# A change to a kernel

A Trainium2 kernel in raw Bass. Each change is traced through the code before it is run; then its result is given, and at the end why.

## The inputs

From the reference program:

~~~python
D_MODEL = 1024
BATCH = 1
SEQ = 512
DEPTH = 1
DA_HEADS = 8
DA_HEAD_DIM = 64
DA_V_DIM = 2 * DA_HEAD_DIM
DA_QK_W = DA_HEADS * 2 * DA_HEAD_DIM
DA_V_W = DA_HEADS * DA_V_DIM
Q_BLOCK = 128
DIL_PAIRS = ((128, 1), (512, 4), (2048, 16))
DIL_HEADS_PER_GROUP = 4
DIL_HEADS = DIL_HEADS_PER_GROUP * len(DIL_PAIRS)
DIL_HEAD_DIM = 64
DIL_W = DIL_HEADS * DIL_HEAD_DIM
DIL_OUT_W = DIL_HEADS_PER_GROUP * DIL_HEAD_DIM
N_BRANCH = 2
IN_COLS = 2 * DA_QK_W + DA_V_W + 3 * DIL_W + N_BRANCH * D_MODEL
ROPE_THETA = 500000.0
ROT_DIM = 16
D_FF = 2816
EPS = 1e-6
NEG = -1e30
DEPTH_2 = 2
N_EVEN = (DEPTH_2 + 1) // 2
N_ODD = DEPTH_2 // 2
ROPE_THETA_2 = 10000.0
BLOCK = 128
A_HEADS = 8
A_KV_HEADS = 2
A_GROUP = A_HEADS // A_KV_HEADS
A_HEAD_DIM = D_MODEL // 16
A_WINDOW = 128
A_WIDTH = A_HEADS * A_HEAD_DIM
A_KV_WIDTH = A_KV_HEADS * A_HEAD_DIM
B_WIDTH = D_MODEL // 2
POOL_WINDOWS = (2, 4, 8, 16)
B_GROUPS = len(POOL_WINDOWS)
B_GROUP_DIM = B_WIDTH // B_GROUPS
C_HEADS = 8
def setup_inputs(seed=0):
    out = dict(first_inputs(seed))
    for name, value in second_inputs(seed + 1).items():
        if name != "x":
            out[name + "_2"] = value
    return out
def setup_inputs(seed=0):
    import zlib
    import numpy as np
    out = dict(_drawn_inputs(seed))
    spreads = {}
    factors = {'g_post_ffn2': 3.168,
     'e_norm_mix_2': 6.667,
     'e_sink_2': 8.0,
     'e_pool_scale_2': 7.427,
     'o_norm_mix_2': 3.296,
     'o_g_cq_2': 21.602,
     'o_g_ckv_2': 59.238,
     'o_conv_b_2': 51.587,
     'o_lru_ba_2': 200.0,
     'o_lru_bx_2': 200.0,
     'norm_mlp_2': 9.907,
     'final_norm_2': 23.114}
    for name, (base, spread) in spreads.items():
        noise = np.random.default_rng([zlib.crc32(name.encode()), seed]).standard_normal(out[name].shape)
        drawn = base * np.exp(spread * noise) if base else spread * noise
        out[name] = __import__('jax').numpy.asarray(drawn.astype(out[name].dtype))
    for name, factor in factors.items():
        out[name] = (out[name] * factor).astype(out[name].dtype)
    return out
~~~

## The kernel

This version passes the check below. Parts that the changes do not touch are left out, as marked.

~~~python
import concourse.bass as bass
from concourse import mybir
from contextlib import ExitStack
import numpy as np
S = 512
D = 1024
FF1 = 2816
FF2 = 4096
EPS = 1e-6
NEG = -1e30
COLS = ["g_pre_ffn1:8", "g_post_ffn1:8", "g_pre_mix:8", "g_post_mix:8", "g_pre_ffn2:8", "g_post_ffn2:8",
        "g_subln:1", "e_norm:8", "pool_scale:4", "o_norm:8", "g_cq:2", "g_ckv:1", "conv_w:16", "conv_b:4",
# ... lines 13 to 31 left out
    plan = []
    def add(key, mat, k0, kts, c0, w):
        plan.append((key, mat, k0, kts, c0, w))
    def col(tag, mat, n, kt=8, k_from=0):
# ... lines 36 to 38 left out
        for half in range(2):
# ... lines 40 to 79 left out
    for half in (1, 0):
# ... lines 81 to 83 left out
        for half in range(2):
# ... lines 85 to 121 left out
        self.i, self.free, self.was = i, (), ()
class Ring:
    def __init__(self, slots, free=()):
# ... lines 125 to 129 left out
        return all(s.free is None for s in self.slots)
    def take(self):
        n = len(self.slots)
        for _ in range(n):
            s = self.slots[self.i % n]
            self.i += 1
            if s.free is not None:
                s.was, s.free = s.free, None
                return s
        raise AssertionError("every buffer is in use")
class Tile:
    def __init__(self, slot, x, m, k0):
        self.slot, self.bank, self.was, self.x, self.m, self.k0, self.end = slot, slot.i, slot.was, x, m, k0, None
    def freed(self, *events):
        self.slot.free = events
def work_order():
    plan = stream_plan()
    CH = head_chunks(plan)
    steps = []
    def put(*a):
        steps.append(a)
    bank = [Slot(i) for i in range(8)]
    G, SB, TB, MB = Ring(bank[0:6]), Ring(bank[2:6]), Ring(bank[6:7]), Ring(bank[7:8])
    T, FT, SSR, SMR = Ring(range(4)), Ring(range(2)), Ring(range(1)), Ring(range(8))
    def share_banks(n):
        G.slots = bank[0:n]
    def out_banks(n):
        SB.slots = bank[2:6] if n == 1 else bank[3:5]
        MB.slots = bank[7:8] if n == 1 else [bank[5], bank[7]]
    def pair_banks(some):
        SB.slots = bank[3:5] if some else bank[2:6]
        TB.slots = [bank[6], bank[7]] if some else bank[6:7]
        MB.slots = bank[5:6] if some else bank[7:8]
    state = {"split": 0}
    closed = set()
    NW = 4
    def split_while(limit):
        while state["split"] < min(limit, len(plan)):
            c = state["split"]
            if c >= NW and c - NW not in closed:
                return
            put("split", c)
            state["split"] += 1
    def split_free():
        split_while(len(plan))
    def opened(key):
        c = CH[key]
        split_while(c + NW)
        assert state["split"] > c, key
        return c
    def feat(keys, x, ring=None, m=128, k_from=0):
        t = Tile((ring or G).take(), x, m, k_from)
        k = k_from
        for ci, key in enumerate(keys):
            c = opened(key)
            kts = plan[c][3]
            last = ci == len(keys) - 1
            if kts > 4:
                put("mm", t, c, 0, 4, k, last)
                yield
                put("mm", t, c, 4, kts, k + 4, last)
            else:
                put("mm", t, c, 0, kts, k, last)
            k += kts
            closed.add(c)
            t.end = ("used", c)
            yield
        return t
    def run(gen):
        while True:
            try:
                next(gen)
            except StopIteration as s:
                return s.value
    def norm_tile(slot_ring):
        return slot_ring.take()
    class Scale:
        def __init__(self):
            self.stage, self.half, self.norm = 2, 0, None
        def begin(self, norm):
            assert self.stage == 2
            self.next, self.stage = norm, 0
        def step(self):
            if self.stage == 0:
# ... lines 214 to 227 stand in the diff
    R = Scale()
    open_sums = {}
    class Sum:
        def __init__(self, norm, ring=None):
            s = (ring or SSR).take()
            self.norm, self.slot, self.first, self.waiting, self.tok = norm, s, True, None, s.was
            self.where = ("ssb" if ring is None else "lt", s.i)
# ... lines 235 to 248 left out
        def late(self):
            if self.waiting:
                q, at, tok = self.waiting
                self.waiting = None
                key = (self.norm, self.j)
                put("sumsq", key, self.where, at, (*tok, *self.tok))
                self.tok = (("ss", key),)
                q.free = (("ss", key),)
        def add(self, src, *after, ring=None, where="tmps"):
            self.late()
            self.square(src, *after, ring=ring, where=where)
        def terms(self):
            out = [(self.where, self.tok)]
            if self.waiting:
                out.append((self.waiting[1], self.waiting[2]))
            return out
    def sums_taken(norm):
        s = open_sums[norm]
# ... lines 267 to 303 stand in the diff
        ts = [Tile(G.take(), x, 128, 0) for _ in keys]
        cs = [opened(key) for key in keys]
        for t, c in zip(ts, cs):
            t.end = ("used", c)
        def one(n, k):
            put("mm", ts[n], cs[n], k, k + 1, k, True)
            if k == 7:
                closed.add(cs[n])
        some = len(keys) // 2
        for ks, ns in (((0, 1, 2), range(some)), ((0, 1, 2), range(some, len(keys))), ((3, 4, 5), range(len(keys)))):
# ... lines 314 to 316 left out
        for n in range(len(keys)):
            one(n, 6)
# ... lines 319 to 325 stand in the diff
        q, u = T.take(), T.take()
        put("gate", s, f, tg.bank, tu.bank, q.i, u.i, tg.end, tu.end, (*q.was, *u.was), afree)
        tg.freed(("g_scaled", (s, f)))
        tu.freed(("u_scaled", (s, f)))
        u.free = (("gated", (s, f)),)
        q.free = (("v_lo", (s, f)),)
    def ffn(s, tag, nxt, natural, afree, yfree, extra):
        end = None
        after = [None] * 8
        sy = None
        for half in range(2):
            f = 0
            if half == 0:
                g0, u0, g1, u1 = side_by_side(("h", s), *[(tag + c + "0", n, 0) for n in range(2) for c in "gu"])
# ... lines 340 to 343 left out
            while f < 11:
                tg = run(feat([(tag + f"g{half}", half * 11 + f, 0)], ("h", s)))
                tu = run(feat([(tag + f"u{half}", half * 11 + f, 0)], ("h", s)))
# ... lines 347 to 350 left out
            if half:
# ... lines 352 to 357 stand in the diff
                    after[n] = (("y0", (s, n)),)
                else:
                    t.freed(("y1", (s, n)))
                    after[n] = (("y1", (s, n)),)
                    sy.add(("y", s, n), ("y1", (s, n)))
                end = t.end
            afree = (end,)
        post_norm(s, ("y", s), after, nxt, hfree, natural)
        return end
    def residual(nxt, x, keys, hfree, k_from=0):
# ... lines 368 to 380 stand in the diff
        ang, kq = FT.take(), FT.take()
# ... lines 382 to 395 left out
        for _ in range(n):
# ... lines 397 to 403 left out
        while key not in done:
# ... lines 405 to 407 left out
    late = []
# ... lines 409 to 476 left out
    sx = Sum(("h", 0))
    for j in range(8):
        sx.add(("x", 0, j), *x_at[j])
    R.begin(("h", 0))
    end = ffn(0, "f1", 1, False, (), (), rotary())
    guard = (end, *x_at[7])
# ... lines 483 to 504 stand in the diff
    def rope(kind, key, t, after, pool=True):
# ... lines 506 to 508 left out
        r.free = s.free = ((name, key),)
        t.freed(("shuffled", key))
# ... lines 511 to 517 left out
        for kk in range(0, 8, 2):
# ... lines 519 to 551 left out
        r.free = es[1].free = (("soft", ("diff", u)),)
# ... lines 553 to 559 left out
        et.free = (("out", ("diff", u)),)
# ... lines 561 to 571 left out
        tb.free = (("oa_lo", h),)
        o.free = (("sub_turn", h),)
# ... lines 574 to 600 left out
    SB.slots, TB.slots = bank[2:6], bank[6:7]
# ... lines 602 to 617 left out
        r.free = (("soft", ("dil", u)),)
# ... lines 619 to 625 left out
        et.free = (("out", ("dil", u)),)
# ... lines 627 to 630 left out
    last, owed = None, 0.0
    for unit in [dil_unit(p, i) for p in range(2) for i in range(4)] + [None]:
# ... lines 633 to 638 left out
        last = unit
    fill(10 ** 6)
    share_banks(6)
    SB.slots, TB.slots = bank[2:6], bank[6:7]
    a_end = (("out", ("dil", (1, 3))), ("p_lo", ("od", 1)), ("p_hi", ("od", 1)))
    for n in range(8):
# ... lines 645 to 656 left out
        t.freed(("pb_gated", n))
        s2.free = (("merged", n),)
# ... lines 659 to 661 left out
    sy = Sum(("y", 1))
# ... lines 663 to 668 stand in the diff
        after.append((("y_wo", n),))
    end = t.end
    post_norm(1, ("y", 1), after, 2, (end, h_end))
    end = ffn(2, "f2", 3, True, (end,), (*x_at[7],), iter(()))
    guard = (end, *x_at[7])
# ... lines 674 to 717 left out
    tk, tv, t0, t1 = side_by_side(("h", 3), ("ek", 0, 0), ("ev", 0, 0), ("eq", 0, 0), ("eq", 1, 0))
# ... lines 719 to 734 left out
    v.free = (("ev_turn", 0),)
    tb.free = (("ve", 3),)
# ... lines 737 to 751 left out
        r.free = (("soft_act", ("even", u)),)
        yield
        et = ET2.take()
        for _ in turn("even", u, es, 2 * m, et, (("soft_act", ("even", u)),)):
# ... lines 756 to 761 left out
        et.free = (("out", ("even", u)),)
# ... lines 763 to 772 left out
    def mlp(l, s, end, nxt):
        afree = (end, *x_at[7])
        def square(t, f):
            q = T.take()
            put("relu", s, f, t.bank, q.i, (t.end, *q.was), afree)
            t.freed(("relu", (s, f)))
            q.free = (("v_lo", (s, f)),)
        for half in range(2):
# ... lines 781 to 790 stand in the diff
                f += 1
            h_end = t.end
            x = ("v", s, half * 16)
            if half == 0:
                for n in range(8):
                    t = run(feat([(f"m{l}d0", n, k0) for k0, _ in groups(16)], x))
# ... lines 797 to 808 left out
    SB.slots, MB.slots, G.slots = bank[3:5], bank[5:6], [*bank[0:3], bank[7]]
# ... lines 810 to 829 left out
    b.free = (("lat_var", 1),)
    for sq, _ in lat:
        sq.free = (("lat_sums", 0),)
# ... lines 833 to 838 left out
    for n, (_, q) in enumerate(lat):
        put("lat_out", n, bs[n // 2].i, q.i)
        put("parts", ("cn", n), ("tmps", q.i), (("lat_out", n),), guard)
        q.free = (("p_lo", ("cn", n)),)
    for which, b in enumerate(bs):
        b.free = (("lat_out", 1 + which),)
# ... lines 845 to 848 left out
        for kk in range(0, 8, 2):
# ... lines 850 to 916 left out
        xc.free = (("lru_ix", (tl, 1)),)
# ... lines 918 to 935 left out
        h0.free = h1.free = xg.free = (("gelu_out", tl),)
        yield
        put("parts", ("cat", 5, 4 + tl), ("lt", q.i), (("gelu_out", tl),), guard)
        q.free = (("p_lo", ("cat", 5, 4 + tl)),)
# ... lines 940 to 946 left out
    for tt in range(4):
        g = G.take()
        put("uv", tt, c, g.i, g.was, guard)
        g.free = (("vo", tt),)
# ... lines 951 to 979 left out
        b.free = (("exp", ("odd", u)),)
# ... lines 981 to 990 left out
        et.free = (("out", ("odd", u)),)
        r.free = (("o_in", u),)
# ... lines 993 to 1000 left out
        o.free = (("odd_back", p),)
        tb.free = (("p_hi", ("cat", 5, p)), ("p_lo", ("cat", 5, p)))
# ... lines 1003 to 1044 left out
        for _ in old:
# ... lines 1046 to 1052 left out
    out_banks(1)
    end_h = ("used", CH[("xg", 3, 0)])
# ... lines 1055 to 1062 stand in the diff
    def __init__(self, sem):
        self.sem, self.n, self.at = sem, 0, {}
    def up(self, key):
        self.n += 1
        if Mark.counting:
            assert key not in self.at, key
            self.at[key] = self.n
        assert self.at[key] == self.n, key
        return self.sem, 1
    def now(self):
        return self.sem, self.n
# ... lines 1074 to 1078 left out
    def up(self):
        self.n += 1
        return self.sem, 1
    def now(self):
        return self.sem, self.n
class Waits:
    def __init__(self, engine):
        self.engine, self.seen = engine, {}
    def wait_ge(self, sem, n):
        if self.seen.get(id(sem), 0) < n:
            self.seen[id(sem)] = n
            self.engine.wait_ge(sem, n)
class Dry:
    def then_inc(self, sem, n):
        return self
    def wait_ge(self, sem, n):
        pass
# ... lines 1096 to 1099 left out
def program(nc, t):
    f32, f32r, i32 = mybir.dt.float32, mybir.dt.float32r, mybir.dt.int32
    A = mybir.AluOpType
    F = mybir.ActivationFunctionType
    AX = mybir.AxisListType
    MUL, ADD, SUB, MAX, MIN = A.mult, A.add, A.subtract, A.max, A.min
    places, ncols = col_places()
    plan, steps, open_sums = work_order()
# ... lines 1108 to 1112 left out
    with ctx:
# ... lines 1114 to 1116 left out
        def mark(name):
            marks[name] = Mark(ctx.enter_context(nc.semaphore("s_" + name)))
            return marks[name]
# ... lines 1120 to 1122 left out
        ya = sb("ya", [128, 8, S])
# ... lines 1124 to 1131 left out
        rb = sb("rb", [128, S])
        rc = sb("rc", [128, S])
        rs = sb("rs", [128, S])
        ident = sb("ident", [128, 128])
        ones = sb("ones", [128, 128])
        sm = sb("sm", [128, 64])
# ... lines 1138 to 1142 left out
        bank = ctx.enter_context(nc.psum_tensor("bank", [128, 8, 512], f32))
        banks = [bank[:, i, :] for i in range(8)]
# ... lines 1145 to 1212 left out
        def C(name, j=0, n=1):
            a = places[name][0] + j
            return cols[:, a:a + n]
# ... lines 1216 to 1228 left out
        def col_of(place):
            return rcs[:, 4 * place[1]:4 * place[1] + 4] if place[0] == "col" else SM(place[1], 4, 4)
        ld = {n: ctx.enter_context(nc.semaphore("s_ld_" + n))
              for n in ("cols", "ident", "pos", "m0", "m12", "c2", "s2", "mw", "icnt", "c3", "s3")}
# ... lines 1233 to 1235 left out
        hi, lo, used = mark("hi"), mark("lo"), mark("used")
        h_hi, h_lo = mark("h_hi"), mark("h_lo")
# ... lines 1238 to 1252 stand in the diff
        score, masked, maxed, exp, soft = mark("score"), mark("masked"), mark("maxed"), mark("exp"), mark("soft")
# ... lines 1254 to 1276 left out
        chain = Chain(ctx.enter_context(nc.semaphore("s_dve_chain")))
# ... lines 1278 to 1310 left out
        for _, _, _, kts, _, w in plan:
# ... lines 1312 to 1334 left out
        def tmps_add(s, j, q, natural):
            if not natural:
                return xa[:, j, :], xa[:, j, :], tmps[:, q, :]
            return (ya[:, j, :].rearrange("q (p r) -> q r p", r=4), tmps[:, q, :].rearrange("q (r p) -> q r p", r=4),
                    xa[:, j, :].rearrange("q (r p) -> q r p", r=4))
        SH8 = [i + 8 if i < 8 else i - 8 if i < 16 else i for i in range(32)]
        SH16 = [(i + 16) % 32 for i in range(32)]
        def sync(sp):
            w = Waits(sp)
            def fetch(c):
                L, i, _ = chunk(c)
# ... lines 1346 to 1351 left out
            for k, *a in steps:
# ... lines 1353 to 1361 left out
                elif k == "rotary" and a[0] == 0:
                    sp.dma_start(rc[:, :].bitcast(i32), t["pos"].partition_broadcast(128)).then_inc(ld["pos"], 16)
# ... lines 1364 to 1375 left out
                elif k == "odd_in":
                    for e in a[0]:
                        w.wait_ge(*at(e))
                    sp.dma_start(rc[64:96, :], t["c3"]).then_inc(ld["c3"], 16)
# ... lines 1380 to 1386 stand in the diff
            w = Waits(pe)
# ... lines 1388 to 1393 stand in the diff
                    kts, cw = plan[c][3], plan[c][5]
                    out = banks[tile.bank][0:tile.m, :]
                    _, _, i = chunk(c)
                    for kk in range(k0, k1):
                        xh, xl, ev_h, ev_l = operand_of(tile.x, k)
                        sh, sl = whi[i][:, kk * cw:kk * cw + cw], wlo[i][:, kk * cw:kk * cw + cw]
                        if plan[c][0][0] == "ukn":
                            sh, sl = whi[i][:, 0:128], wlo[i][:, 0:128]
                        first = k == tile.k0
# ... lines 1403 to 1412 left out
                        if end:
                            p.then_inc(*used.up(c))
                        k += 1
                elif k == "mm1":
                    tile, c, kk, k, last = a
                    out = banks[tile.bank][:, :]
                    _, _, i = chunk(c)
# ... lines 1420 to 1427 left out
                    w.wait_ge(*lo[c])
# ... lines 1429 to 1447 stand in the diff
                            w.wait_ge(*ev_l)
# ... lines 1449 to 1472 stand in the diff
                    for i in range(4):
# ... lines 1474 to 1479 stand in the diff
                    waits(was)
                    pe.matmul(banks[b][:, 0:2], ones[:, :], SM(7, 0, 2), start=True, stop=True).then_inc(*lam_mm.up(0))
# ... lines 1482 to 1618 left out
                elif k == "uv":
                    tt, c, b, was, guard = a
                    _, _, i = chunk(c)
# ... lines 1622 to 1631 left out
        def scalar(act):
            w = Waits(act)
            def waits(events):
                for e in events:
                    w.wait_ge(*load_of(e))
            for k, *a in steps:
                if k == "split":
# ... lines 1639 to 1641 left out
                    if c >= NW:
                        w.wait_ge(*used[c - NW])
                    act.activation(whi[j][:, 0:L], wraw[i][:, 0:L], F.Copy).then_inc(*hi.up(c))
# ... lines 1645 to 1647 left out
                elif k == "operand":
                    s, j, after = a
                    waits(after)
                    act.activation(hhi[:, j, :], X(s)[:, j, :], F.Copy, scale=gain(s, j)).then_inc(*h_hi.up((s, j)))
# ... lines 1652 to 1654 left out
                    act.activation(buf(where), buf(src), F.Square).then_inc(*sq.up(key))
                elif k == "rb":
# ... lines 1657 to 1662 stand in the diff
                    act.activation(tmps[:, q, :], tmps[:, q, :], F.Silu).then_inc(*silu.up((s, f)))
                    w.wait_ge(*gated[s, f])
                    waits(afree)
                    act.activation(ahl[s][0][:, f % 11, :], tmps[:, q, :], F.Copy).then_inc(*v_hi.up((s, f)))
                elif k == "down":
                    s, half, n, b, end, yfree = a
                    if half == 0:
                        w.wait_ge(*at(end))
                        waits(yfree)
                        act.activation(ya[:, n, :], banks[b][:, :], F.Copy).then_inc(*y0.up((s, n)))
                elif k == "relu":
# ... lines 1674 to 1678 left out
                    act.activation(ahl[s][0][:, f % 16, :], tmps[:, q, :], F.Copy).then_inc(*v_hi.up((s, f)))
# ... lines 1680 to 1689 left out
                elif k == "tm_out":
                    tag, n, tt, b, end, cw, c0, norm, half, guard = a
                    if tt % 2:
# ... lines 1693 to 1696 left out
                        act.activation(dst[:, tt, c0:c0 + cw], banks[b][:, 0:cw], F.Copy,
                                       scale=rcs[:, 4 * half + tt:4 * half + tt + 1]).then_inc(*tm_act.up((tag, n, tt)))
# ... lines 1699 to 1857 left out
                elif k == "lru_tanh":
                    tl, gs, ths, was = a
                    for dr in range(2):
# ... lines 1861 to 1863 left out
                        act.activation(buf(("lt", ths[dr])), buf(("lt", gs[2 * dr])), F.Tanh,
                                       scale=DC(40 + 4 * dr + tl)).then_inc(*lru_tanh.up((tl, dr)))
                elif k == "lru_exp":
                    tl, dr, r, q, was = a
                    w.wait_ge(*lru_tanh[tl, dr])
                    act.activation(buf(("lt", r)), buf(("lt", r)), F.Exp,
                                   scale=DC(32 + 4 * dr + tl)).then_inc(*lru_exp.up((tl, dr)))
# ... lines 1871 to 1883 left out
                elif k == "gelu_tanh":
                    tl, q = a
                    w.wait_ge(*gelu_arg[tl])
                    act.activation(buf(("lt", q)), buf(("lt", q)), F.Tanh,
                                   scale=float(np.sqrt(2 / np.pi) * 0.044715)).then_inc(*gelu_th.up(tl))
        def vector(dve):
            w = Waits(dve)
            def waits(events):
                for e in events:
                    w.wait_ge(*load_of(e))
# ... lines 1894 to 1897 left out
            c3 = float(np.float32(TWO_PI - c1 - c2))
# ... lines 1899 to 1907 stand in the diff
                    w.wait_ge(*chain.now())
                    dve.scalar_tensor_tensor(u, u, -0.5, v, MUL, MUL).then_inc(*chain.up())
                    w.wait_ge(*chain.now())
                    p = dve.scalar_tensor_tensor(r, u, 1.5, r, ADD, MUL)
# ... lines 1912 to 1914 left out
            for k, *a in steps:
                if k == "init":
# ... lines 1917 to 1919 left out
                    dve.tensor_scalar(DC(16), C("g_subln"), 1.0 - 0.2, None, MUL).then_inc(*dcols_set.up(0))
# ... lines 1921 to 1938 left out
                elif k == "rstd":
# ... lines 1940 to 1946 left out
                    dve.tensor_scalar(v, banks[b][:, 0:4], 1.0 / n, EPS, MUL, ADD).then_inc(*var.up(norm))
                    w.wait_ge(*var[norm])
                    root(r, v, u).then_inc(*rstd.up(norm))
                elif k == "sub_root":
# ... lines 1951 to 1957 left out
                    dve.scalar_tensor_tensor(v, HC(h, "sq"), 1.0 / 128, u, MUL, ADD).then_inc(*chain.up())
                    w.wait_ge(*chain.now())
                    root(r, v, u).then_inc(*sub_root.up(h))
                elif k == "post":
                    s, j, b, q, after = a
                    w.wait_ge(*dcols_set[0])
                    waits(after)
# ... lines 1965 to 1975 stand in the diff
                    w.wait_ge(*at(ge))
                    waits(was)
                    dve.tensor_tensor(tmps[:, q, :], banks[gb][:, :], rb[:, :], MUL).then_inc(*g_scaled.up((s, f)))
                    w.wait_ge(*at(ue))
                    dve.tensor_tensor(tmps[:, u, :], banks[ub][:, :], rb[:, :], MUL).then_inc(*u_scaled.up((s, f)))
# ... lines 1981 to 1983 left out
                elif k == "down":
                    s, half, n, b, end, yfree = a
                    if half == 1:
                        w.wait_ge(*at(end))
                        w.wait_ge(*y0[s, n])
                        dve.tensor_tensor(ya[:, n, :], ya[:, n, :], banks[b][:, :], ADD).then_inc(*y1.up((s, n)))
                elif k == "resid":
                    nxt, n, b, after = a
# ... lines 1992 to 2294 left out
                elif k == "gelu_in":
                    tl, b, where, after = a
                    w.wait_ge(*rbm["h", 5])
                    waits(after)
                    dve.tensor_tensor(buf(where), banks[b][:, :], rb[:, :], MUL).then_inc(*xg_scaled.up(tl))
                elif k == "gelu_arg":
                    tl, xg, q = a
                    qv = buf(("lt", q))
                    w.wait_ge(*gelu_sq[tl])
                    dve.scalar_tensor_tensor(qv, qv, 1.0 / 0.044715, buf(xg), ADD, MUL).then_inc(*gelu_arg.up(tl))
                elif k == "gelu_mul":
                    tl, xg, q = a
                    w.wait_ge(*gelu_th[tl])
                    dve.scalar_tensor_tensor(buf(("lt", q)), buf(("lt", q)), 1.0, buf(xg), ADD, MUL).then_inc(*chain.up())
                elif k == "gelu_out":
                    tl, h0, q = a
                    w.wait_ge(*chain.now())
                    w.wait_ge(*lru_sum[tl])
# ... lines 2313 to 2322 stand in the diff
                for e in events:
                    w.wait_ge(*load_of(e))
            for k, *a in steps:
                if k == "init":
                    pool.memset(ones[:, :], 1.0).then_inc(*ones_set.up(0))
                    before = ones_set
                elif k == "gate":
                    s, f, gb, ub, q, u, ge, ue, was, afree = a
                    w.wait_ge(*silu[s, f])
                    w.wait_ge(*u_scaled[s, f])
# ... lines 2333 to 2346 stand in the diff
                        dst, rows, _, tab = rope_of(kind)
# ... lines 2348 to 2353 left out
                        w.wait_ge(*before.now())
                        pool.tensor_tensor(s, s, rs[rows, :], MUL).then_inc(*rope_sin.up(key))
                        before = rope_sin
# ... lines 2357 to 2359 left out
                        w.wait_ge(*before.now())
                        pool.tensor_tensor(dst, r, s, ADD).then_inc(*roped.up(key))
                        before = roped
                elif k == "merge":
                    n, b, s2, where, after, a_end = a
                    w.wait_ge(*pb_gated[n])
                    w.wait_ge(*pa_gated[n])
# ... lines 2367 to 2372 stand in the diff
                    pool.memset(up[0][:, :], 0.0)
                    pool.memset(up[1][:, :], 0.0)
                    pool.memset(up[2][:, :], 0.0).then_inc(*up_zero.up(0))
                    before = up_zero
                elif k == "window":
# ... lines 2378 to 2382 left out
                    w.wait_ge(*before.now())
                    pool.tensor_tensor(tmps[:, q, :], up[cur][:, 16:528], icnt[:, g, :], MUL).then_inc(*w_cnt.up(g))
                    before = w_cnt
                    w.wait_ge(*w_cnt[g])
                    w.wait_ge(*before.now())
                    pool.tensor_tensor(tmps[:, q, :], tmps[:, q, :], up[0][:, 16:528], SUB).then_inc(*w_sub.up(g))
                    before = w_sub
                elif k == "odd_in":
# ... lines 2391 to 2393 left out
                    before = xrp_zero
                elif k == "lru_in":
                    tl, gs, xc = a
                    for dr in range(2):
# ... lines 2398 to 2402 left out
                        before = lru_ix
# ... lines 2404 to 2410 left out
        for engine in (sync, tensor, scalar, vector, gpsimd):
# ... lines 2412 to 2414 left out
        chain.n = 0
# ... lines 2416 to 2443 left out
    tt = np.arange(S)
# ... lines 2445 to 2506 left out
    plan = stream_plan()
    stream = np.empty(sum(128 * kts * n for _, _, _, kts, _, n in plan), f)
    at = 0
    for _, mat, k0, kts, c0, n in plan:
# ... lines 2511 to 2515 left out
    def put(name, vecs):
        a, n = places[name]
        flat = np.asarray(vecs).reshape(n, 128).T
        cols[:, a:a + n] = flat
# ... lines 2520 to 2555 left out
~~~

## The check

Each version is built for the chip and then run in the instruction-level simulator with its race detector on. The run must end, and the outputs must be finite and agree with the reference within bounds. A version can fail by a data race, a semaphore race, a deadlock, NaN or inf, wrong values, a read of memory that it has not written, or a refusal by the build. The simulator fills memory that was never written with NaN and refuses most reads of bytes that still belong to an earlier tile.

## Change 1, to the kernel above

~~~diff
--- before.py
+++ after.py
@@ -214,14 +214,14 @@
                 self.norm = self.next
                 self.half ^= 1
                 b, q = MB.take(), SMR.take()
-                put("sums", self.norm, b.i, b.was)
+                put("sums", self.norm, b.i, b.was, None)
                 put("rstd", self.norm, b.i, q.i, q.was, ("col", self.half), D)
                 sums_taken(self.norm)
                 b.free = (("var", self.norm),)
                 q.free = (("rstd", self.norm),)
             elif self.stage == 1:
                 b = MB.take()
-                put("spread", self.norm, b.i, b.was, ("col", self.half))
+                put("spread", self.norm, b.i, b.was, ("col", self.half), None)
                 put("rb", self.norm, b.i)
                 b.free = (("rb", self.norm),)
             self.stage = min(self.stage + 1, 2)
@@ -267,37 +267,40 @@
         s.slot.free = (("sums", norm),)
         if s.waiting:
             s.waiting[0].free = (("sums", norm),)
-    def rstd_spread(norm, n, ring=None):
-        ring = ring or MB
-        b, q = ring.take(), SMR.take()
-        put("sums", norm, b.i, b.was)
+    def rstd_spread(norm, n):
+        b, q, spare = MB.take(), SMR.take(), TB.take()
+        put("sums", norm, b.i, (*b.was, *spare.was), spare.i)
         put("rstd", norm, b.i, q.i, q.was, ("sm", q.i), n)
         sums_taken(norm)
         b.free = (("var", norm),)
-        b = ring.take()
-        put("spread", norm, b.i, b.was, ("sm", q.i))
-        q.free = (("spread", norm),)
+        b = MB.take()
+        put("spread", norm, b.i, b.was, ("sm", q.i), spare.i if norm[0] == "y" else None)
+        q.free, spare.free = (("spread", norm),), ()
+        b.col = ("sm", q.i)
         return b
     x_at = {}
     def operand(s, j, free):
         put("operand", s, j, (*x_at[j], *free))
     def post_norm(s, norm, after, nxt, hfree, natural=False):
         b = rstd_spread(norm, D)
+        split_while(state["split"] + 1)
         sx = Sum(("h", nxt))
         for j in range(9):
             if j < 8:
                 q = T.take()
                 put("post", s, j, b.i, q.i, (("spread", norm), *after[j], *q.was))
-                who = "x_dve" if j == 0 else "x_pool"
-                put("post_add", s, j, q.i, natural, who, (("post", (s, j)), *x_at[j]))
-                q.free = ((who, (nxt, j)),)
-                x_at[j] = ((who, (nxt, j)),)
             if j > 0:
                 operand(nxt, j - 1, hfree)
+            if j < 8:
+                put("post_add", s, j, q.i, natural, (("post", (s, j)), *x_at[j]))
+                q.free = (("x_dve", (nxt, j)),)
+                x_at[j] = (("x_dve", (nxt, j)),)
+            if j > 0:
                 sx.late()
                 sx.square(("x", nxt, j - 1), *x_at[j - 1])
             if j == 2:
                 split_free()
+        sx.late()
         b.free = (("post", (s, 7)),)
         R.begin(("h", nxt))
     def side_by_side(x, *keys):
@@ -319,7 +322,7 @@
             one(n, 7)
             if n < len(keys) - 1:
                 split_free()
-            if n == 0:
+            if n == 1:
                 R.step()
         return ts
     def gate(s, f, tg, tu, afree):
@@ -352,6 +355,8 @@
                 sy = Sum(("y", s))
             for n in range(8):
                 t = run(feat([(tag + f"d{half}", n, k0) for k0, _ in groups(11)], ("v", s, half * 11)))
+                if sy:
+                    sy.late()
                 put("down", s, half, n, t.bank, t.end, yfree)
                 if half == 0:
                     t.freed(("y0", (s, n)))
@@ -368,13 +373,17 @@
         sx = Sum(("h", nxt))
         for n in range(8):
             t = run(feat(keys(n), x, k_from=k_from))
+            sx.late()
             put("resid", nxt, n, t.bank, (t.end, *x_at[n]))
             t.freed(("x_dve", (nxt, n)))
             x_at[n] = (("x_dve", (nxt, n)),)
             if nxt < 7:
                 operand(nxt, n, hfree)
             sx.add(("x", nxt, n), ("x_dve", (nxt, n)))
+            if nxt == 7:
+                put("final_in", n)
         if nxt < 7:
+            sx.late()
             R.begin(("h", nxt))
         return t.end
     def rotary():
@@ -483,22 +492,26 @@
     QK = Ring(range(8), guard)
     EB = Ring(range(6), guard)
     put("mix_masks", guard)
-    def token_major(tag, n, nch, w, c0, gd):
-        ts = [Tile(G.take(), ("h", 1), 128, 0) for _ in range(4)]
-        for c in range(nch):
-            ci = opened((tag, n, c))
-            put("tm", ts, ci, plan[ci][3] * c, c == 0, c == nch - 1, w)
-            closed.add(ci)
-            if c > 1:
+    def token_major(tag, n, nch, w, c0, gd, some=4):
+        for t0 in range(0, 4, some):
+            ts = [Tile(G.take(), ("h", 1), 128, 0) for _ in range(some)]
+            for c in range(nch):
+                ci = opened((tag, n, c))
+                put("tm", ts, ci, plan[ci][3] * c, c == nch - 1, w, t0)
+                if t0 + some == 4:
+                    closed.add(ci)
+                if c == 0 and R.stage == 1:
+                    R.step()
+            if R.stage == 0:
                 R.step()
-        for tt in range(4):
-            while R.stage < 2:
-                R.step()
-            put("tm_out", tag, n, tt, ts[tt].bank, ("used", ci), w, c0, R.norm, R.half, gd)
-            ts[tt].freed(("tm_act" if tt % 2 else "tm_dve", (tag, n, tt)))
+            for i, t in enumerate(ts):
+                tt = t0 + i
+                put("tm_out", tag, n, tt, t.bank, ("used", ci) if t0 + some == 4 else ("tm_part", ci), w, c0, R.norm,
+                    R.half, gd)
+                t.freed(("tm_act" if tt % 2 else "tm_dve", (tag, n, tt)))
     x7 = x_at[7]
     token_major("va", 0, 4, 512, 0, x7)
-    token_major("va", 1, 4, 512, 512, x7)
+    token_major("va", 1, 4, 512, 512, x7, 2)
     while R.stage < 2:
         R.step()
     put("scale_tables", 1, (("rot", 0), ("rot_act", 6)))
@@ -663,6 +676,7 @@
     after = []
     for n in range(8):
         t = run(feat([("wo", n, 0)], ("mg",)))
+        sy.late()
         put("wo_out", n, t.bank, (t.end, *a_end))
         sy.add(("y", 1, n), ("y_wo", n))
         t.freed(("y_wo", n))
@@ -781,10 +795,11 @@
             f = 0
             if half == 0:
                 ts = side_by_side(("h", s), *[(f"m{l}u0", n, 0) for n in range(3)])
+                ts.append(run(feat([(f"m{l}u0", 3, 0)], ("h", s))))
                 R.step()
                 for f, t in enumerate(ts):
                     square(t, f)
-                f = 3
+                f = 4
             while f < 16:
                 t = run(feat([(f"m{l}u{half}", half * 16 + f, 0)], ("h", s)))
                 square(t, half * 16 + f)
@@ -1055,8 +1070,10 @@
     end = residual(6, ("cat", 5), lambda n: [("oo", n, 0)], (end_h,), 3)
     mlp(1, 6, end, 7)
     b = rstd_spread(("h", 7), D)
-    for j in range(8):
-        put("final", j, b.i, (("spread", ("h", 7)), *x_at[j]))
+    second = G.take()
+    put("final_spread", second.i, second.was, b.col)
+    for j in (0, 1, 6, 2, 3, 7, 4, 5):
+        put("final", j, b.i)
     assert len(closed) == len(plan)
     return plan, steps, open_sums
 class Mark:
@@ -1238,15 +1255,17 @@
         sq, ss = mark("sq"), mark("ss")
         sums, spread = mark("sums"), mark("spread")
         var, rstd, rbm = mark("var"), mark("rstd"), mark("rb")
-        x_dve, x_pool, x_in = mark("x_dve"), mark("x_pool"), mark("x_in")
+        x_dve, x_in = mark("x_dve"), mark("x_in")
         ones_set, dcols_set = mark("ones_set"), mark("dcols_set")
-        post, final = mark("post"), mark("final")
+        post, final, final_pool, final_in = mark("post"), mark("final"), mark("final_pool"), mark("final_in")
+        final_spread = mark("final_spread")
         g_scaled, u_scaled, silu, gated = mark("g_scaled"), mark("u_scaled"), mark("silu"), mark("gated")
         v_hi, v_lo = mark("v_hi"), mark("v_lo")
         y0, y1, y_wo = mark("y0"), mark("y1"), mark("y_wo")
         relu, relu_sq = mark("relu"), mark("relu_sq")
         rot_sin, rot, lam_exp, lam_in, lam_mm, lam = (mark("rot_sin"), mark("rot"), mark("lam_exp"), mark("lam_in"),
                                                       mark("lam_mm"), mark("lam"))
+        tm_part = mark("tm_part")
         tm_act, tm_dve, tables = mark("tm_act"), mark("tm_dve"), mark("tables")
         shuffled, rope_cos, rope_sin = mark("shuffled"), mark("rope_cos"), mark("rope_sin")
         roped, roped_v = mark("roped"), mark("roped_v")
@@ -1380,7 +1399,7 @@
                     sp.dma_start(rs[64:96, :], t["s3"]).then_inc(ld["s3"], 16)
                 elif k == "final":
                     j = a[0]
-                    w.wait_ge(*final[j])
+                    w.wait_ge(*(final[j] if j < 6 else final_pool[j]))
                     sp.dma_start(t["out"][:, j, :], ya[:, j, :]).then_inc(s_out, 16)
             w.wait_ge(s_out, 128)
         def tensor(pe):
@@ -1388,6 +1407,9 @@
             def waits(events):
                 for e in events:
                     w.wait_ge(*at(e))
+            def keep_busy(b, n):
+                for _ in range(n if b is not None else 0):
+                    pe.matmul(banks[b][:, 0:128], ones[:, :], ident[:, :], start=True, stop=True)
             for k, *a in steps:
                 if k == "mm":
                     tile, c, k0, k1, k, last = a
@@ -1429,19 +1451,20 @@
                     p = pe.matmul(out, sl, xh, start=False, stop=True)
                     p.then_inc(*marks[tile.end[0]].up(tile.end[1]))
                 elif k == "tm":
-                    tiles, c, k, first, last, cw = a
+                    tiles, c, k, last, cw, t0 = a
                     _, _, i = chunk(c)
                     kts = plan[c][3]
                     for kk in range(kts):
-                        for tt in range(4):
+                        for n, tile in enumerate(tiles):
+                            tt = t0 + n
                             xh, xl, ev_h, ev_l = operand_of(("h", 1), k)
                             xh, xl = xh[:, tt * 128:tt * 128 + 128], xl[:, tt * 128:tt * 128 + 128]
                             sh, sl = whi[i][:, kk * cw:kk * cw + cw], wlo[i][:, kk * cw:kk * cw + cw]
-                            out = banks[tiles[tt].bank][:, 0:cw]
+                            out = banks[tile.bank][:, 0:cw]
                             w.wait_ge(*hi[c])
                             w.wait_ge(*ev_h)
                             if k == 0:
-                                waits(tiles[tt].was)
+                                waits(tile.was)
                             pe.matmul(out, xh, sh, start=k == 0, stop=False)
                             w.wait_ge(*lo[c])
                             pe.matmul(out, xh, sl, start=False, stop=False)
@@ -1449,24 +1472,29 @@
                             p = pe.matmul(out, xl, sh, start=False, stop=last and kk == kts - 1)
                             if kk == kts - 1 and tt == 3:
                                 p.then_inc(*used.up(c))
+                            elif last and kk == kts - 1 and n == len(tiles) - 1:
+                                p.then_inc(*tm_part.up(c))
                         k += 1
                 elif k == "init":
                     w.wait_ge(ld["ident"], 16)
                     w.wait_ge(*ones_set[0])
                     pe.matmul(banks[0][0:1, 0:1], ident[:, 0:1], ones[:, 0:1], start=True, stop=True)
                 elif k == "sums":
-                    norm, b, was = a
+                    norm, b, was, busy = a
                     terms = open_sums[norm].terms()
                     w.wait_ge(*ones_set[0])
                     waits(was)
                     for n, (where, tok) in enumerate(terms):
+                        if n == len(terms) - 1:
+                            keep_busy(busy, 3)
                         waits(tok)
                         for i in range(4):
                             p = pe.matmul(banks[b][:, i:i + 1], buf(where)[:, i * 128:i * 128 + 128], ones[:, 0:1],
                                           start=n == 0 and i == 0, stop=n == len(terms) - 1 and i == 3)
                     p.then_inc(*sums.up(norm))
+                    keep_busy(busy, 7)
                 elif k == "spread":
-                    norm, b, was, col = a
+                    norm, b, was, col, busy = a
                     w.wait_ge(*rstd[norm])
                     waits(was)
                     r = col_of(col)
@@ -1474,6 +1502,16 @@
                         p = pe.matmul(banks[b][:, i * 128:i * 128 + 128], r[:, i:i + 1].to_broadcast([128, 128]),
                                       ident[:, :], start=True, stop=True)
                     p.then_inc(*spread.up(norm))
+                    keep_busy(busy, 9)
+                elif k == "final_spread":
+                    b, was, col = a
+                    waits(was)
+                    r = col_of(col)
+                    w.wait_ge(*rstd["h", 7])
+                    for i in range(4):
+                        p = pe.matmul(banks[b][:, i * 128:i * 128 + 128], r[:, i:i + 1].to_broadcast([128, 128]),
+                                      ident[:, :], start=True, stop=True)
+                    p.then_inc(*final_spread.up(0))
                 elif k == "lambda":
                     b, was = a
                     w.wait_ge(*lam_in[0])
@@ -1657,6 +1695,13 @@
                     norm, b = a
                     w.wait_ge(*spread[norm])
                     act.activation(rb[:, :], banks[b][:, :], F.Copy).then_inc(*rbm.up(norm))
+                elif k == "final_spread":
+                    b, was, col = a
+                    w.wait_ge(*final_spread[0])
+                    act.activation(rb[:, :], banks[b][:, :], F.Copy).then_inc(*rbm.up(("h", 7)))
+                elif k == "final_in":
+                    n, = a
+                    act.activation(ya[:, n, :], ya[:, n, :], F.Copy, scale=C("final", n)).then_inc(*final_in.up(n))
                 elif k == "gate":
                     s, f, gb, ub, q, u, ge, ue, was, afree = a
                     w.wait_ge(*g_scaled[s, f])
@@ -1899,9 +1944,7 @@
             ang, kq = ftmps[:, 0, :], ftmps[:, 1, :]
             last_norm = None
             def root(r, v, u):
-                dve.tensor_scalar(r.bitcast(i32), v.bitcast(i32), 1, None, A.arith_shift_right).then_inc(*chain.up())
-                w.wait_ge(*chain.now())
-                dve.tensor_scalar(r.bitcast(i32), r.bitcast(i32), -1.0, 1597463007.0, MUL, ADD).then_inc(*chain.up())
+                dve.tensor_scalar(r.bitcast(i32), v.bitcast(i32), -0.5, 1597463007.0, MUL, ADD).then_inc(*chain.up())
                 for it in range(3):
                     w.wait_ge(*chain.now())
                     dve.tensor_tensor(u, r, r, MUL).then_inc(*chain.up())
@@ -1965,11 +2008,10 @@
                     dve.scalar_tensor_tensor(tmps[:, q, :], ya[:, j, :], post_gain(s, j), banks[b][:, :], MUL,
                                              MUL).then_inc(*post.up((s, j)))
                 elif k == "post_add":
-                    s, j, q, natural, who, after = a
-                    if who == "x_dve":
-                        waits(after)
-                        o, qv, xv = tmps_add(s, j, q, natural)
-                        dve.tensor_tensor(o, qv, xv, ADD).then_inc(*x_dve.up((s + 1, j)))
+                    s, j, q, natural, after = a
+                    waits(after)
+                    o, qv, xv = tmps_add(s, j, q, natural)
+                    dve.tensor_tensor(o, qv, xv, ADD).then_inc(*x_dve.up((s + 1, j)))
                 elif k == "gate":
                     s, f, gb, ub, q, u, ge, ue, was, afree = a
                     w.wait_ge(*rbm["h", s])
@@ -2313,10 +2355,11 @@
                     dve.scalar_tensor_tensor(buf(("lt", q)), buf(("lt", q)), 0.5, buf(("lt", h0)), MUL,
                                              MUL).then_inc(*gelu_out.up(tl))
                 elif k == "final":
-                    j, b, after = a
-                    waits(after)
-                    dve.scalar_tensor_tensor(ya[:, j, :], ya[:, j, :], C("final", j), banks[b][:, :], MUL,
-                                             MUL).then_inc(*final.up(j))
+                    j, b = a
+                    if j < 6:
+                        w.wait_ge(*spread["h", 7])
+                        w.wait_ge(*final_in[j])
+                        dve.tensor_tensor(ya[:, j, :], ya[:, j, :], banks[b][:, :], MUL).then_inc(*final.up(j))
         def gpsimd(pool):
             w = Waits(pool)
             def waits(events):
@@ -2333,14 +2376,6 @@
                     w.wait_ge(*before.now())
                     pool.tensor_tensor(tmps[:, q, :], tmps[:, q, :], tmps[:, u, :], MUL).then_inc(*gated.up((s, f)))
                     before = gated
-                elif k == "post_add":
-                    s, j, q, natural, who, after = a
-                    if who == "x_pool":
-                        waits(after)
-                        o, qv, xv = tmps_add(s, j, q, natural)
-                        w.wait_ge(*before.now())
-                        pool.tensor_tensor(o, qv, xv, ADD).then_inc(*x_pool.up((s + 1, j)))
-                        before = x_pool
                 elif k == "rope":
                     kind, key, b, ri, si, after, by_pool = a
                     if by_pool:
@@ -2367,6 +2402,13 @@
                     w.wait_ge(*before.now())
                     pool.tensor_tensor(buf(where), buf(where), tmps[:, s2, :], ADD).then_inc(*merged.up(n))
                     before = merged
+                elif k == "final" and a[0] >= 6:
+                    j = a[0]
+                    w.wait_ge(*rbm["h", 7])
+                    w.wait_ge(*final_in[j])
+                    w.wait_ge(*before.now())
+                    pool.tensor_tensor(ya[:, j, :], ya[:, j, :], rb[:, :], MUL).then_inc(*final_pool.up(j))
+                    before = final_pool
                 elif k == "even_in":
                     waits(a[0])
                     w.wait_ge(*before.now())
~~~

### Trace

1. Hunks in order.
- `Scale.step`: `sums` and `spread` steps gain a trailing `None`.
- `rstd_spread`: loses `ring`, takes a `TB` bank `spare`, stores `b.col`.
- `post_norm`: one extra split, `operand` moved ahead of the next `post_add`, all adds on `x_dve`, closing `sx.late()`.
- `side_by_side`: `R.step()` at `n == 1`.
- `ffn`, `residual`, `wo`: earlier `late()`; `residual` adds `final_in` for `nxt == 7`.
- `token_major`: `some` tiles per pass, `tm_part`, `R.step` moved.
- `mlp`: a fourth up tile before `R.step`.
- Tail: `final_spread`, reordered `final`.
- Marks: minus `x_pool`, plus `final_pool`, `final_in`, `final_spread`, `tm_part`.
- Engines: DMA waits, `keep_busy`, `tm`, `final_spread` on PE and ACT, `final_in` on ACT, shorter `root`, DVE `post_add` and `final`, Pool `final`.

2. Step layouts. `put("sums", ...)` carries norm, b, was, busy at both printed sites; PE unpacks `norm, b, was, busy`. `spread` carries five and unpacks five. `tm` puts `ts, ci, k, last, w, t0` and unpacks `tiles, c, k, last, cw, t0`. `post_add` carries five and unpacks five. `final` carries two, `final_spread` three on both engines. All agree.

3. `spare`. Can `keep_busy` write a bank that another engine still reads? `put("sums", norm, b.i, (*b.was, *spare.was), spare.i)` makes PE `waits(was)` before the first dummy matmul. `spare.free = ()` then gives the bank back with no event. The last dummies are nine after `spread`. The next writer of the bank is a PE matmul later in the same queue, and the Trainium skill (PSUM page) says matmuls start and complete in program order. A later reader waits for that later matmul. Closed.

Can the dummies destroy bits of the open `sums` group? Three are issued between the group's terms, with `start=True`. The clear covers only their own bank, and `spare` is a different slot from `b`, because `MB.take()` has already set `b.free` to None. `p.then_inc(*sums.up(norm))` stays on the last real matmul. Operands `ones` and `ident` are [128, 128], the output 128 columns. Legal. Every transposer using `TB` that is printed frees it (`tb.free = ...`), so the take has a slot.

4. `post_norm` trips. j=0: `post`, then `post_add` with `x_dve` (nxt,0). j=1: `post` 1, `operand(nxt, 0)` waiting on `x_at[0]`, now `x_dve`, then `post_add` 1, then `late` and `square` of x 0. j=8: `operand` 7, `square` 7; then `sx.late()` folds the last one. `x_at[j-1]` is set on the trip before it is read. `T` holds at most q and one waiting square out of four. DVE waits on `post` (s,j) before reading `tmps` q and, in the natural case, before overwriting `ya[:, j]`; so read-after-write and write-after-read are covered. The removed Pool block leaves no printed `x_pool` use. Its `before` simply stays at the preceding Pool mark.

With `late()` done, `terms()` yields one place with token `("ss", key)`, and `n == 0` is also the last term. `start` and `stop` still come out right. The extra split needs `c - NW` closed, and its `used` increment sits earlier on PE. No cycle.

5. Earlier `late()` in `ffn`, `residual`, `wo`. In `ffn` and `residual`, `sumsq` of n-1 now precedes the DVE step n. Its square depends on the step n-1 result only, and the repeated `late()` in `add` finds `waiting` None. No cycle.

6. `token_major`. va 0: `some=4`, one pass; stage is 0, so c=0 does not step. After the loop `R.step()` issues `sums` and `rstd` and sets `R.norm`, `R.half`; `tm_out` then uses `rcs`, written by `rstd`. The printed scale needs no `rb`; the wait lines of `tm_out` are left out. va 1: t0=0 takes two tiles; c=0 with stage 1 issues `spread` and `rb`. Chunks c..c+3 are not closed in this pass. `opened` of the fourth needs chunk c-1 closed, which is va 0's last: satisfied, and four slots hold exactly four chunks. Pass t0=2 reopens them, all already split, and closes each.

`used`: in pass 0 tt is 0 and 1, so only `tm_part.up(c)` fires, on the last kk of the last chunk at n=1. In pass 2, tt=3 fires `used` once per chunk. Each key rises once. The `tm_part` increment on the last matmul covers tile 0 too, as PE completes in order. Start is `k == 0` for each new tile and each tile fills its own bank.

7. `side_by_side` and `mlp`. With three or more keys n==1 exists, so the step still happens once. In `mlp` a fourth tile is taken before any square frees one: is there a fourth `G` bank? The `G` settings before both `mlp` calls are in left-out lines; the smallest printed list that could apply, `[*bank[0:3], bank[7]]`, has four with `MB` on bank 5, and `share_banks(6)` gives six. Nothing printed shows a shortage. Loop f runs 0..3 and then 4..15: sixteen squares.

8. `root`. `-0.5*bits + 1597463007` replaces shift, negate, add. The Trainium skill (VectorE page) says integer operands are converted and exact only below 2^24, so the seed is off by tens of units in a 23-bit mantissa. Three Newton trips remain and remove that. The first instruction reads `v` after `w.wait_ge(*var[norm])`, the chain wait or `w.wait_ge(*lat_var[1])`, and the loop opens with a chain wait before `r` is read. Closed.

9. `final_in`. `act.activation(ya[:, n, :], ya[:, n, :], F.Copy, scale=C("final", n))` has no wait of its own. Who orders it after DVE's residual? `sx.add(("x", nxt, n), ("x_dve", (nxt, n)))` is put directly before it, and its square is `act.activation(buf(where), buf(src), F.Square)` on ACT, passed `x_dve` as its condition. ACT's counter has thus passed `x_dve` (7,n). The exact wait line is left out, but the square reads the same bytes and needs it. Square reads `ya[n]`, then `final_in` overwrites it: a write after a read on one engine, and the ACT queue is strict FIFO (PSUM page of the Trainium skill). No value passes between them, but only this queue order, and no wait, stands between the earlier read and the later instruction's write. The sum later uses the squares, not `ya`. `cols` is read by ACT gains from the first operand on.

10. `final`. DVE j=0..5 waits `spread["h",7]` and `final_in[j]`, reads bank b. Pool j=6,7 waits `rbm["h",7]` and `final_in[j]`, reads `rb` in SBUF, so Pool touches no PSUM. ACT reads `second`, a different slot from b because b is never freed; no bank conflict. Is `rb` still read by DVE when ACT overwrites it? ACT waits `final_spread[0]`, PE waits `rstd["h",7]`, and that DVE instruction follows all DVE reads of `rb` for h 6. Closed. `b.col` names the SM column written by the same `rstd`; no later `SMR.take()` is printed. Sync picks `final[j] if j < 6 else final_pool[j]`; eight DMAs give 128. Marks rise 0..5 and 6,7 in step order. Final scale times rstd is the same product as before.

11. Weighing. Three more semaphores net; the total cannot be formed. The riskiest new access is the in-place `final_in` on ACT: the `x_dve` condition on the square put just before it orders it after DVE's residual, while its overwrite after the square's read has no wait and rests on ACT's queue order alone. The dummies' bank is closed by `*spare.was`. No fault was found; the remaining risk lies in left-out bank settings and wait lines. The forecast is a pass.

Verdict before the run: it passes the check (chance of passing: 80 in 100).

### Result

The version passed the check. It also gave the right result on a Trainium2 chip.

## Why change 1 passed

A near version failed with a data race:

~~~text
PsumBankConflict: PSUM bank conflict (core 0): DVE READ(bank) and the earlier Activation READ(bank) both use PSUM bank 7, partitions 0-31, and nothing orders them: the earlier instruction is Activation instruction #1422 and engine DVE is only synchronized with Activation instructions through #1420.
Prior Instruction I-4195 : ACT Activation wait:S[s_spread]>=11 out=[dt.float32@rb_set:[[512, 128], [1, 512]]] in=[dt.float32@bank_set+3584:[[4096, 128], [1, 512]], 0, 1, 0] func=ActivationFunctionType.Copy  update:S[s_rb]++1
[cut]
~~~

From that version to this one (the hunks that bear on the fault; 11 others are left out):

~~~diff
--- before.py
+++ after.py
@@ -275,6 +275,7 @@
         b.free = (("var", norm),)
         b = MB.take()
-        put("spread", norm, b.i, b.was, ("sm", q.i), spare.i)
+        put("spread", norm, b.i, b.was, ("sm", q.i), spare.i if norm[0] == "y" else None)
         q.free, spare.free = (("spread", norm),), ()
+        b.col = ("sm", q.i)
         return b
     x_at = {}
@@ -1059,5 +1071,6 @@
     mlp(1, 6, end, 7)
     b = rstd_spread(("h", 7), D)
-    put("rb", ("h", 7), b.i)
+    second = G.take()
+    put("final_spread", second.i, second.was, b.col)
     for j in (0, 1, 6, 2, 3, 7, 4, 5):
         put("final", j, b.i)
@@ -1246,4 +1259,5 @@
         ones_set, dcols_set = mark("ones_set"), mark("dcols_set")
         post, final, final_pool, final_in = mark("post"), mark("final"), mark("final_pool"), mark("final_in")
+        final_spread = mark("final_spread")
         g_scaled, u_scaled, silu, gated = mark("g_scaled"), mark("u_scaled"), mark("silu"), mark("gated")
         v_hi, v_lo = mark("v_hi"), mark("v_lo")
@@ -1486,4 +1504,13 @@
                     p.then_inc(*spread.up(norm))
                     keep_busy(busy, 9)
+                elif k == "final_spread":
+                    b, was, col = a
+                    waits(was)
+                    r = col_of(col)
+                    w.wait_ge(*rstd["h", 7])
+                    for i in range(4):
+                        p = pe.matmul(banks[b][:, i * 128:i * 128 + 128], r[:, i:i + 1].to_broadcast([128, 128]),
+                                      ident[:, :], start=True, stop=True)
+                    p.then_inc(*final_spread.up(0))
                 elif k == "lambda":
                     b, was = a
@@ -1669,4 +1696,8 @@
                     w.wait_ge(*spread[norm])
                     act.activation(rb[:, :], banks[b][:, :], F.Copy).then_inc(*rbm.up(norm))
+                elif k == "final_spread":
+                    b, was, col = a
+                    w.wait_ge(*final_spread[0])
+                    act.activation(rb[:, :], banks[b][:, :], F.Copy).then_inc(*rbm.up(("h", 7)))
                 elif k == "final_in":
                     n, = a
~~~

The near version broke at the end of the kernel. `b` holds the `("h", 7)` spread, and DVE's `final` for j < 6 reads `banks[b]` directly. Pool cannot reach PSUM, so j = 6 and 7 need an SBUF copy in `rb`, which ACT makes from PSUM.

The near version issued `put("rb", ("h", 7), b.i)`, so ACT copied from the bank DVE was reading. The message shows ACT's Copy into `rb` after `s_spread>=11`, from `bank_set+3584`, which is bank 7 (7 × 512). It also shows a DVE READ of bank 7 ordered with ACT only through #1420, not #1422. The DVE instruction is not named; it is likely `final`, whose waits are `spread["h", 7]` and `final_in[j]`, neither of which follows that copy.

The rule comes from the message and the Trainium skill's PSUM page: two engines on one bank and quadrant collide, reads against reads included.

This version takes `second = G.take()` while `b` is still held. `Ring.take` skips a slot whose `free` is None, and the rings share `Slot` objects, so `second` cannot be `b`. PE repeats the spread there from `b.col`, and ACT copies from it after `final_spread[0]`. The two reads no longer share a bank and need no order. No chip run of the near version is shown.

The trace in hindsight. The forecast was right. Step 10 decided it: "ACT reads `second`, a different slot from b because b is never freed; no bank conflict", which is the very point where the near version failed.

Step 3 is false for one call: "The last dummies are nine after `spread`". For `("h", 7)` the argument is `spare.i if norm[0] == "y" else None`, so none follow that spread; the last are the seven after `sums`. Its conclusion stands.

Step 7 rested on `G` settings in left-out lines, step 9 on the square's left-out wait, and step 4's count of `T` on the left-out default ring of `square`. The pass settles that these did not fail in this build.

To carry over. When a change gives a second engine its own read of a PSUM bank that another engine already reads, check that a semaphore orders the two reads or that they use different banks or different quadrants of the bank; both being reads does not make it safe.
